# A change to a kernel

A Trainium2 kernel in raw Bass. Each change is traced through the code before it is run; then its result is given, and at the end why.

## The inputs

From the reference program:

~~~python
D_MODEL = 1024
BATCH = 1
SEQ = 256
DEPTH = 2
CTX_LEN = 256
GRID_W = 64
A_HEADS = 4
A_HD = 64
A_VD = 2 * A_HD
A_QK = A_HEADS * 2 * A_HD
A_VW = A_HEADS * A_VD
M_HEADS = 4
M_QK = 64
M_V = 128
M_QKW = M_HEADS * M_QK
M_VW = M_HEADS * M_V
G_HEADS = 4
G_HD = 128
G_W = G_HEADS * G_HD
CONV_K = 5
BRANCH_W = 512
D_FF = 4 * D_MODEL
CHUNK = 64
Q_BLOCK = 128
ROPE_BASE = 10000.0
EPS = 1e-6
IN_SPLITS = (A_QK, A_QK, A_VW,
             M_QKW, M_QKW, M_VW, M_VW, 4 * M_HEADS,
             G_W, G_W, G_W, G_W, 4 * G_HEADS,
             3 * D_MODEL)
D_IN = sum(IN_SPLITS)
kernel_name = 'hybrid_diffattn_mlstm_gdn_dit_trunk'
_drawn_inputs = setup_inputs
def setup_inputs(seed: int = 0) -> dict:
    key = jax.random.key(seed)
    ks = jax.random.split(key, 24)
    f32 = jnp.float32
    def nrm(k, shape, scale):
        return jax.random.normal(k, shape, f32) * scale
    dt = jnp.exp(jax.random.uniform(ks[15], (DEPTH, 2, G_HEADS), f32, math.log(1e-3), math.log(1e-1)))
    return {
        'x': nrm(ks[0], (BATCH, SEQ, D_MODEL), 1.0),
        'c': nrm(ks[1], (BATCH, D_MODEL), 1.0),
        'ctx': nrm(ks[2], (BATCH, CTX_LEN, D_MODEL), 1.0),
        'c_ctx': nrm(ks[3], (D_MODEL,), 1.0),
        'w_ada': nrm(ks[4], (DEPTH, D_MODEL, 6 * D_MODEL), 0.5 * D_MODEL ** -0.5),
        'b_ada': nrm(ks[5], (DEPTH, 6 * D_MODEL), 0.02),
        'norm_gains': 1.0 + nrm(ks[6], (DEPTH, 4, D_MODEL), 0.02),
        'w_in': nrm(ks[7], (DEPTH, D_MODEL, D_IN), D_MODEL ** -0.5),
        'b_in': nrm(ks[8], (DEPTH, D_IN), 0.02),
        'a_lambda': nrm(ks[9], (DEPTH, 4, A_HD), 0.1),
        'a_norm': 1.0 + nrm(ks[10], (DEPTH, A_VD), 0.02),
        'm_fbias': jnp.linspace(3.0, 6.0, M_HEADS, dtype=f32)[None, None, :] + nrm(ks[11], (DEPTH, 2, M_HEADS), 0.1),
        'm_norm': 1.0 + nrm(ks[12], (DEPTH, M_HEADS, M_V), 0.02),
        'g_conv': nrm(ks[13], (DEPTH, CONV_K, 3 * G_W), CONV_K ** -0.5),
        'g_alog': jnp.log(jax.random.uniform(ks[14], (DEPTH, 2, G_HEADS), f32, 1.0, 16.0)),
        'g_dtbias': dt + jnp.log(-jnp.expm1(-dt)),
        'g_norm': 1.0 + nrm(ks[16], (DEPTH, G_HD), 0.02),
        'w_branch': nrm(ks[17], (DEPTH, 3, BRANCH_W, D_MODEL), BRANCH_W ** -0.5),
        'w_out': nrm(ks[18], (DEPTH, D_MODEL, D_MODEL), D_MODEL ** -0.5),
        'w_ff1': nrm(ks[19], (DEPTH, D_MODEL, D_FF), D_MODEL ** -0.5),
        'w_ff2': nrm(ks[20], (DEPTH, D_FF, D_MODEL), D_FF ** -0.5),
    }
def setup_inputs(seed=0):
    import zlib
    import numpy as np
    out = dict(_drawn_inputs(seed))
    spreads = {}
    factors = {'a_lambda': 4.987, 'a_norm': 8.0, 'm_norm': 8.0, 'g_norm': 8.0}
    for name, (base, spread) in spreads.items():
        noise = np.random.default_rng([zlib.crc32(name.encode()), seed]).standard_normal(out[name].shape)
        drawn = base * np.exp(spread * noise) if base else spread * noise
        out[name] = __import__('jax').numpy.asarray(drawn.astype(out[name].dtype))
    for name, factor in factors.items():
        out[name] = (out[name] * factor).astype(out[name].dtype)
    return out
~~~

## The kernel

This version passes the check below. Parts that the changes do not touch are left out, as marked.

~~~python
import math
from contextlib import ExitStack
import numpy as np
import concourse.bass as bass
from concourse import mybir
F32 = mybir.dt.float32
BF16 = mybir.dt.bfloat16
U8 = mybir.dt.uint8
ALU = mybir.AluOpType
ACT = mybir.ActivationFunctionType
AX_X = mybir.AxisListType.X
P = 128
DEPTH, DM, CTX, LAT = 2, 1024, 256, 256
TOK = CTX + LAT
KD = DM // P
NT = TOK // P
HEADS, A_HD, M_QK, M_V, G_HD = 4, 64, 64, 128, 128
CONV_K, D_FF, GRID_W = 5, 4096, 64
FT = D_FF // P
EPS = 1e-6
LEVELS = 7
RING = 4
CW = 2048
# ... lines 24 to 27 left out
B_ADA, R_C = 64, 112
# ... lines 29 to 34 stand in the diff
    ident = np.eye(P, dtype=np.float32)
    tri_f = (k[:, None] <= k[None, :]).astype(np.float32)
# ... lines 37 to 44 left out
    inv_freq = np.float32(10000.0) ** (-np.arange(0, half, 2, dtype=np.float32) / np.float32(half))
    tok = np.arange(LAT)
# ... lines 47 to 59 stand in the diff
        blk = k >> lv
# ... lines 61 to 63 left out
def plan():
    segs, chunks, where, gaps, beside = [], [], {}, {}, {}
    taken = {"act": 0, "dve": 0}
    def chunk(l, kind, i):
        chunks.append([l, kind, i, None])
        return len(chunks) - 1
    def seg(l, kind, i, c, engine, bank=None, evacuated=True):
        n = len(segs)
        if evacuated:
            taken[engine] += 1
        if bank is None:
            bank = len([s for s in segs if s[4] < 2 and s[1] != "ff2"]) % 2
        segs.append((l, kind, i, c, bank,
                     engine if evacuated else None, taken[engine]))
        if c is not None:
            chunks[c][3] = n
        where.setdefault((l, kind), []).append(n)
        return n
    def group(l, kind, engine, order=range(4), bank=None):
        for i in order:
            if i % 2 == 0:
# ... lines 85 to 102 stand in the diff
        count = 0
# ... lines 104 to 127 stand in the diff
                for nb in range(2):
                    bg = chunk(l, "bg", (b, 2 * half + nb))
# ... lines 130 to 133 left out
        for nb in range(4):
# ... lines 135 to 137 left out
        for n in range(16):
            c = chunk(l, "ff1", n)
            for i in range(2):
                seg(l, "ff1", 2 * n + i, c, "act")
        for nb in range(4):
# ... lines 143 to 149 stand in the diff
                 const_f, const_b, const_m, out):
    SEGS, CHUNKS, WHERE, IN_GAP, BESIDE = plan()
    def tokens(l):
        return (0, TOK) if l < DEPTH - 1 else (CTX, LAT)
    with ExitStack() as stack:
        def sb(name, shape, dt=F32):
            return stack.enter_context(nc.sbuf_tensor(name, shape, dt))
# ... lines 157 to 168 stand in the diff
        cm = sb("cm", [P, 2, LEVELS, P], U8)
        ones = sb("ones", [P, P])
        cols1 = sb("cols1", [P, DEPTH, P])
        cols2 = sb("cols2", [P, DEPTH, P])
# ... lines 173 to 177 left out
        xt = sb("xt", [P, KD, TOK])
        ht = sb("ht", [P, KD, TOK])
        ring = sb("ring", [P, RING, CW])
        arena = sb("arena", [P, 19480])
        work = sb("work", [P, 18, 512])
        def part(at, n):
            return arena[:, at:at + n]
        gq = part(0, 2048).rearrange("p (h t) -> p h t", h=4)
        gk = part(2048, 2048).rearrange("p (h t) -> p h t", h=4)
# ... lines 187 to 196 left out
        aq, ak, av = gq, gk, gk_tok
        hidden = part(0, 16384).rearrange("p (f t) -> p f t", f=FT)
        ot_of = {1: part(0, 4096).rearrange("p (k t) -> p k t", k=KD), 3: work[:, 0:8, :]}
# ... lines 200 to 206 left out
        silu_c = sb("silu_c", [P, 2, KD])
        ada = sb("ada", [P, 2, 48, 2])
        mod_scale = sb("mod_scale", [P, 2, KD, 2])
        out_gate = sb("out_gate", [P, 2, KD, 2])
# ... lines 211 to 221 left out
        gstate = sb("gstate", [P, 2, HEADS, G_HD])
        row_buf = sb("row_buf", [P, 8, P])
# ... lines 224 to 230 stand in the diff
        mstate = gstate[:, :, :, :].rearrange("p d h c -> p (d h c)")[:, 0:4 * (M_V + 1)]\
            .rearrange("p (d i c) -> p d i c", d=2, i=2)
        amax = sb("amax", [P, 2, 8])
        post_stat = sb("post_stat", [P, NT, HEADS])
        names = (
# ... lines 236 to 245 stand in the diff
            "ml_small ml_rows ml_exp ml_cols ml_ecol ml_arg ml_decay ml_qk ml_p ml_qb ml_qg ml_kw ml_num "
# ... lines 247 to 251 left out
        S = {n: sem(n) for n in names}
# ... lines 253 to 255 left out
        block = stack.enter_context(nc.Block())
# ... lines 257 to 266 left out
        def compact(a, lv):
            return a.rearrange("p (h b s) -> p h b s", h=HEADS, s=2 ** lv)
        def sofar(counts, l):
# ... lines 270 to 275 stand in the diff
            return WHERE[(l, kind)][i]
        def token_tiles(l):
            t0, n = tokens(l)
# ... lines 279 to 283 left out
        def attn_units(l):
# ... lines 285 to 290 stand in the diff
            return bank[3][:, 129 * i:129 * i + 129]
        @block.sync
        def _(sp):
            sp.dma_start(cf[:, :], const_f).then_inc(S["consts_in"], 16)
# ... lines 295 to 350 left out
        def _(pool):
            steps = [0]
            def link(ins):
                steps[0] += 1
                ins.then_inc(S["pool_step"], 1)
                pool.wait_ge(S["pool_step"], steps[0])
# ... lines 357 to 359 left out
            for l in range(DEPTH):
# ... lines 361 to 364 left out
                pool.dma_start(fdt_bias[:, l, 8:16], flat(g_dtbias[l])).then_inc(S["params_in"], 16)
# ... lines 366 to 378 stand in the diff
# ... lines 379 to 382 left out
                for j in range(8):
                    t0, n = seg_tokens(l, "gq" if j < 4 else "gk")
# ... lines 385 to 392 left out
                for p in range(4):
# ... lines 394 to 399 left out
                    for d in range(2):
                        pool.wait_ge(G[d]["neg"], g + 1)
                        keys = four(gk_tok[:, CHUNK_OF[d][p], :])
                        for tile, at in ((6, 12), (7, 4)):
# ... lines 404 to 409 stand in the diff
# ... lines 410 to 418 left out
# ... lines 419 to 424 stand in the diff
# ... lines 425 to 428 left out
                    nc.gpsimd.tensor_tensor(merged[:, cc, 0:n], merged[:, cc, 0:n], gated[j % 2][:, 0:n],
# ... lines 430 to 439 stand in the diff
            def link(ins):
                steps[0] += 1
                ins.then_inc(S["act_step"], 1)
                act.wait_ge(S["act_step"], steps[0])
# ... lines 444 to 449 stand in the diff
                    return
                act.wait_ge(S["dense_ready"], n + 1)
# ... lines 452 to 460 stand in the diff
# ... lines 461 to 478 left out
                elif kind == "bg":
# ... lines 480 to 483 left out
                    nc.scalar.activation(gate_sig[k % 2][:, 0:tn], ps[:, 0:tn], ACT.Sigmoid,
# ... lines 485 to 498 stand in the diff
            act.wait_ge(S["ones_set"], 1)
            act.wait_ge(S["masks_ready"], 1)
            for l in range(DEPTH):
                act.wait_ge(S["cols_psum"], 2 * l + 1)
                nc.scalar.copy(cols1[:, l, :], bank[2 + 2 * l][:, 0:P]).then_inc(S["cols_ready"], 1)
                act.wait_ge(S["cols_psum"], 2 * l + 2)
                nc.scalar.copy(cols2[:, l, 0:98], bank[3 + 2 * l][:, 0:98]).then_inc(S["cols_ready"], 1)
            act.wait_ge(S["cols_ready"], 4)
            nc.scalar.activation(silu_c[:, :, :].rearrange("p a k -> p (a k)"), cols1[:, 0, R_C:R_C + 16],
                                 ACT.Sigmoid).then_inc(S["csig"], 1)
            for k in range(KD):
                act.wait_ge(S["xtr_psum"], k + 1)
                nc.scalar.copy(xt[:, k, :], bank[4 + k % 4][:, :]).then_inc(S["xtr_ready"], 1)
            act.wait_ge(S["lam_sum"], 1)
            nc.scalar.activation(lam2[:, :, :], lam2[:, :, :], ACT.Exp).then_inc(S["lam_exp"], 1)
# ... lines 514 to 533 stand in the diff
            def modulate(l, which):
# ... lines 535 to 541 stand in the diff
                        cond = 1 if a < CTX else 0
                        last = nc.scalar.activation(ht[:, k, a:a + CTX], work[:, k, a - t0:a - t0 + CTX], ACT.Identity,
                                                    scale=mod_scale[:, s, k, cond:cond + 1],
                                                    bias=ada[:, l % 2, 24 * s + k, cond:cond + 1])
                    last.then_inc(S["h_ready"], 1)
            eps_col = sb("eps_col", [P, 2])
            link(nc.scalar.activation(eps_col[:, 0:1], ones[:, 0:1], ACT.Copy, scale=EPS))
            for l in range(DEPTH):
                if l == 0:
# ... lines 551 to 556 stand in the diff
                nc.scalar.activation(beta[:, :, :], gates[:, :, 24:32], ACT.Exp, scale=-1.0)
                nc.scalar.activation(egate[:, :, :], egate[:, :, :], ACT.Ln, bias=1.0).then_inc(S["gates_exp"], 1)
                def conv_sigmoid(j):
                    t0, n = seg_tokens(l, "gq" if j < 4 else "gk")
# ... lines 561 to 564 left out
                def l2_root(j):
                    t0, n = seg_tokens(l, "gq" if j < 4 else "gk")
# ... lines 567 to 569 left out
# ... lines 570 to 576 stand in the diff
# ... lines 577 to 652 left out
                for k in range(steps_a):
# ... lines 654 to 657 left out
                    for j in range(32 // steps_a // 2 * k, 32 // steps_a // 2 * (k + 1)):
                        dense(l, "bg", [j])
# ... lines 660 to 665 stand in the diff
                norm(l, 2)
# ... lines 667 to 671 left out
        def _(dve):
            steps = [0]
            def link(ins):
                steps[0] += 1
                ins.then_inc(S["dve_step"], 1)
# ... lines 677 to 682 stand in the diff
            def take(n):
# ... lines 684 to 686 left out
# ... lines 687 to 693 stand in the diff
                                                  cols1[:, l, at:at + 2].unsqueeze(2).broadcast_to((P, 2, 2)), ALU.add)
                elif kind == "gate":
                    ins = nc.vector.tensor_tensor(gates[:, :, :], ps[:, 0:128].rearrange("p (t c) -> p t c", t=NT),
# ... lines 697 to 743 left out
            nc.vector.tensor_reduce(lam2[:, :, :], lam_prod, op=ALU.add, axis=AX_X).then_inc(S["lam_sum"], 1)
# ... lines 745 to 754 left out
            def normed(l, which):
                t0, n = (0, TOK) if which == 0 else tokens(l)
                root_to_rstd(l, which)
                for k in range(KD):
                    nc.vector.tensor_tensor(work[:, k, 0:n], xt[:, k, t0:t0 + n], rstd[:, 0:n], ALU.mult)\
                        .then_inc(S["scaled_ready"], 1)
# ... lines 761 to 786 stand in the diff
                two = lambda a: a.unsqueeze(1).broadcast_to((P, NT, a.shape[1]))
# ... lines 788 to 801 left out
                nc.vector.tensor_scalar(nbeta[:, :, :], beta[:, :, :], -1.0, None, ALU.mult).then_inc(S["gates_ready"], 1)
# ... lines 803 to 844 left out
                for p in range(4):
# ... lines 846 to 885 left out
                    for lv in range(1, LEVELS):
# ... lines 887 to 889 left out
                        for d in range(2):
# ... lines 891 to 893 left out
                            if lv < LEVELS - 1:
                                dve.wait_ge(G[d]["t"], (LEVELS - 2) * g + lv)
                                nc.vector.copy_predicated(parity(slot(d, 4), lv, d), mask(1 - d, d),
                                                          compact(bank[4 * d + 3][:, 0:256], lv)).then_inc(G[d]["tout"], 1)
                            dve.wait_ge(G[d]["u"], k)
                            nc.vector.copy_predicated(parity(slot(d, 3), lv, 1 - d), mask(d, 1 - d),
# ... lines 900 to 905 stand in the diff
# ... lines 906 to 960 left out
                for u, (d, t) in enumerate(UNITS):
# ... lines 962 to 986 left out
                    if gives:
# ... lines 988 to 995 left out
                        nc.vector.tensor_tensor(work[:, 1, 256:512], bank[6][:, 0:256], work[:, 0, 256:512], ALU.mult)\
# ... lines 997 to 1002 stand in the diff
# ... lines 1003 to 1024 left out
                    ins.then_inc(S["ml_state"], 1)
                    if gives:
# ... lines 1027 to 1032 stand in the diff
                    dve.wait_ge(S["rope_psum"], n + 1)
                    link(nc.vector.tensor_tensor(dst, dst, cos_t, ALU.mult))
                    link(nc.vector.tensor_tensor(work[:, 4, 0:256], bank[4 + j % 2][:, 0:256], sin_t, ALU.mult))
                    nc.vector.tensor_tensor(dst, dst, work[:, 4, 0:256], ALU.add).then_inc(S["rope_out"], 1)
# ... lines 1037 to 1083 left out
        def _(pe):
# ... lines 1085 to 1093 left out
            def dense(l, kind, idx=None):
                for n in WHERE[(l, kind)] if idx is None else [WHERE[(l, kind)][k] for k in idx]:
                    segment(n)
            def segment(n, start=0, end=4):
                l, kind, i, ch, bk, engine, _ = SEGS[n]
                ps = bank[bk]
# ... lines 1100 to 1106 stand in the diff
                if kind == "ada":
                    for k in range(2 * start, 2 * end):
                        last = mm(ps[0:2, 0:256], silu_c[:, :, k], w[:, k, :], start=k == 0, stop=k == KD - 1)
                elif kind == "adat":
                    evacuated(pe, seg_of(l, "ada", i))
# ... lines 1112 to 1117 stand in the diff
# ... lines 1118 to 1127 left out
                                      start=k == 0, stop=k == KD - 1)
# ... lines 1129 to 1134 stand in the diff
                    b, cc = i
# ... lines 1136 to 1157 left out
                nc.tensor.transpose(bank[2 + 2 * l][:, 0:P], rows1[:, l, :], ident).then_inc(S["cols_psum"], 1)
                nc.tensor.transpose(bank[3 + 2 * l][:, 0:98], rows2[0:98, l, :], ident[0:98, 0:98]).then_inc(S["cols_psum"], 1)
# ... lines 1160 to 1162 left out
            for k in range(KD):
# ... lines 1164 to 1167 left out
                last.then_inc(S["xtr_psum"], 1)
            pe.wait_ge(S["xtr_ready"], KD)
            pe.wait_ge(S["masks_ready"], 1)
# ... lines 1171 to 1189 stand in the diff
                    if j >= 2:
                        pe.wait_ge(S["l2_root"], 8 * l + j - 1)
# ... lines 1192 to 1197 stand in the diff
                    dense(l, "gz", [h])
# ... lines 1199 to 1345 left out
                for u, (d, t) in enumerate(UNITS):
# ... lines 1347 to 1399 left out
# ... lines 1400 to 1405 stand in the diff
                    src = (aq if j < 4 else ak)[:, j % 4, CTX:TOK]
                    if j >= 2:
                        pe.wait_ge(S["rope_out"], 8 * l + j - 1)
                    mm(bank[4 + j % 2][:, 0:LAT], rope_r, src, start=True, stop=True).then_inc(S["rope_psum"], 1)
# ... lines 1410 to 1447 left out
# ... lines 1448 to 1461 stand in the diff
                        last = nc.tensor.transpose(bank[2 + 2 * t + hf][:, q * P:(q + 1) * P],
# ... lines 1463 to 1466 left out
def kernel(**inputs):
# ... lines 1468 to 1476 left out
    for name, a in every:
        arrays[f"in_{name}"] = a
        args.append(nc.dram_tensor(f"in_{name}", a.shape, _mybir.dt.from_np(a.dtype), kind="ExternalInput").ap())
    args.append(nc.dram_tensor("out_0", (1, LAT, DM), F32, kind="ExternalOutput").ap())
# ... lines 1481 to 1483 left out
~~~

## The check

Each version is built for the chip and then run in the instruction-level simulator with its race detector on. The run must end, and the outputs must be finite and agree with the reference within bounds. A version can fail by a data race, a semaphore race, a deadlock, NaN or inf, wrong values, a read of memory that it has not written, or a refusal by the build. The simulator fills memory that was never written with NaN and refuses most reads of bytes that still belong to an earlier tile.

## Change 1, to the kernel above

~~~diff
--- before.py
+++ after.py
@@ -29,6 +29,7 @@
 R_GAIN, R_CONV, R_AN, R_MN, R_GN = 0, 32, 92, 93, 97
 UNITS = [(0, 0), (1, 1), (0, 1), (1, 0), (0, 2), (1, 3), (0, 3), (1, 2)]
 FIRST_VISIT = {0, 1, 4, 5}
+ADA_NOW = 8
 GAPS = 2 * (LEVELS - 1)
 def shape_constants():
     k = np.arange(P)
@@ -47,13 +48,11 @@
     row, col = (tok // GRID_W).astype(np.float32), (tok % GRID_W).astype(np.float32)
     ar, ac = row[:, None] * inv_freq, col[:, None] * inv_freq
     ang = np.concatenate([ar, ar, ac, ac] * 2, axis=-1).T.astype(np.float32)
-    sel = np.zeros((P, HEADS, P), np.float32)
     selp = np.zeros((P, 2, P), np.float32)
     for h in range(HEADS):
-        sel[h, h, :] = 1.0
         selp[h, h // 2, 64 * (h % 2):64 * (h % 2) + 64] = 1.0
     f = np.concatenate([ident, tri_f, tri_b, rope, np.cos(ang), np.sin(ang),
-                        sel.reshape(P, -1), selp.reshape(P, -1)], axis=1).astype(np.float32)
+                        selp.reshape(P, -1)], axis=1).astype(np.float32)
     b = np.stack([ident, (1 - tri_f) * -1e30, (1 - tri_b) * -1e30], axis=1).astype(np.float32)
     m = np.zeros((P, 2, LEVELS, P), np.float32)
     for lv in range(LEVELS):
@@ -85,18 +84,20 @@
                 group.chunk = chunk(l, kind, i // 2)
             n = seg(l, kind, i, group.chunk, engine, bank)
         return n
-    def modulation(l, n, banks=(None, None)):
-        got = [seg(l, "ada", n, chunk(l, "ada", n), "act", banks[0])]
-        if n > 0:
-            got.append(seg(l, "adat", n - 1, None, "dve", banks[1]))
-        return got
+    def columns(block, bank=None):
+        l, n, c = block
+        return seg(l, "adam", n, c, "dve", bank)
+    block = None
     for l in range(DEPTH):
         if l == 0:
-            for n in range(24):
-                modulation(l, n)
-            seg(l, "adat", 23, None, "dve")
+            for n in range(ADA_NOW):
+                seg(l, "ada", n, chunk(l, "ada", n), "act")
+                if n > 0:
+                    seg(l, "adat", n - 1, None, "dve")
+            seg(l, "adat", ADA_NOW - 1, None, "dve")
+        group(l, "gq", "act", [0])
         seg(l, "gate", 0, None, "dve")
-        group(l, "gq", "act")
+        group(l, "gq", "act", [1, 2, 3])
         group(l, "gk", "act")
         group(l, "gv", "act")
         group(l, "gz", "dve")
@@ -104,24 +105,25 @@
         for p in range(4):
             pieces = []
             for q in range(4):
+                if block is not None:
+                    pieces.append([(columns(block, 2 + 4 * (count % 2)), 0, 4)])
+                    count += 1
+                n = ADA_NOW + 4 * p + q
+                block = (l, n, chunk(l, "ada", n))
                 if q < 3:
                     kind, i = (("mqk", "mv", "mo")[(3 * p + q) // 4], (3 * p + q) % 4)
                     n = group(l, kind, "act" if kind == "mo" else "dve", [i], 2 + 4 * (count % 2))
                     count += 1
                     pieces += [[(n, k, k + 1)] for k in range(4)]
-                if l + 1 < DEPTH:
-                    got = modulation(l + 1, 4 * p + q, (2 + 4 * (count % 2), 2 + 4 * ((count + 1) % 2)))
-                    count += len(got)
-                    pieces += [[(got[0], 0, 2)], [(got[0], 2, 4)] + [(n, 0, 4) for n in got[1:]]]
             for x in range(GAPS):
                 gaps[(l, p, x)] = sum(pieces[x * len(pieces) // GAPS:(x + 1) * len(pieces) // GAPS], [])
         for u in range(8):
-            beside[(l, u)] = [group(l, ("aq", "ak", "av")[m // 4], "dve", [m % 4])
-                              for m in range(12 * u // 8, 12 * (u + 1) // 8)]
-            if l + 1 < DEPTH:
-                beside[(l, u)] += modulation(l + 1, 16 + u)
-                if u == 7:
-                    beside[(l, u)].append(seg(l + 1, "adat", 23, None, "dve"))
+            beside[(l, u)] = [columns(block)] if block is not None else []
+            block = (l + 1, u, chunk(l + 1, "ada", u)) if l + 1 < DEPTH else None
+            beside[(l, u)] += [group(l, ("aq", "ak", "av")[m // 4], "dve", [m % 4])
+                               for m in range(12 * u // 8, 12 * (u + 1) // 8)]
+        beside[(l, 8)] = [columns(block)] if block is not None else []
+        block = None
         for b in (2, 1, 0):
             for half in range(2):
                 wb = chunk(l, "wb", (b, half))
@@ -143,7 +145,7 @@
             for kc in range(4):
                 c = chunk(l, "ff2", (nb, kc))
                 for i in range(2):
-                    seg(l, "ff2", (nb, kc, i), c, "act", bank=2 + (2 * nb + i) % 6, evacuated=kc == 3)
+                    seg(l, "ff2", (nb, kc, i), c, "act", bank=2 + (2 * nb + i) % 5, evacuated=kc == 3)
     return segs, chunks, where, gaps, beside
 def hybrid_trunk(nc, x, c, ctx, c_ctx, w_ada, b_ada, norm_gains, w_in, b_in, a_lambda, a_norm,
                  m_fbias, m_norm, g_conv, g_alog, g_dtbias, g_norm, w_branch, w_out, w_ff1, w_ff2,
@@ -157,12 +159,12 @@
         def sem(name):
             return stack.enter_context(nc.semaphore(name))
         bank = [stack.enter_context(nc.psum_tensor(f"bank{i}", [P, 512], F32)) for i in range(8)]
-        cf = sb("cf", [P, 4 * P + 2 * LAT + 6 * P])
+        cf = sb("cf", [P, 4 * P + 2 * LAT + 2 * P])
         ident, tri = cf[:, 0:P], [cf[:, P:2 * P], cf[:, 2 * P:3 * P]]
         rope_r = cf[:, 3 * P:4 * P]
         cos_t, sin_t = cf[:, 512:768], cf[:, 768:1024]
-        sel = [cf[0:4, 1024 + h * P:1024 + (h + 1) * P] for h in range(HEADS)]
-        selp = [cf[0:4, 1536 + i * P:1536 + (i + 1) * P] for i in range(2)]
+        sel = [cf[0:4, h:h + 1].broadcast_to((HEADS, P)) for h in range(HEADS)]
+        selp = [cf[0:4, 1024 + i * P:1024 + (i + 1) * P] for i in range(2)]
         cb = sb("cb", [P, 3, P], BF16)
         ident_b = cb[:, 0, :]
         mask_b = [cb[:, 1 + d, :].unsqueeze(1).broadcast_to((P, HEADS, P)) for d in range(2)]
@@ -224,7 +226,9 @@
         mrow = row_buf[0:4, :, :]
         grow = [mrow[:, 4 * d:4 * d + 3, :] for d in range(2)]
         rstd = row_buf[:, 0:4, :].rearrange("p a c -> p (a c)")
-        ada_rows = sb("ada_rows", [2, 2, 256])
+        ada_sums = sb("ada_sums", [P, 2, 2, 256])
+        ada_product = sb("ada_product", [P, 256])
+        ada_rows = ada_sums[0:2, :, 0, :]
         mmax = sb("mmax", [4, 2])
         mcol = sb("mcol", [P, 16])
         mden = sb("mden", [P, 8])
@@ -236,10 +240,10 @@
             "consts_in params_in rows_in x_in chunk_in0 chunk_in1 chunk_in2 chunk_in3 gatew_in out_stored "
             "ones_set masks_ready pads_set states_zero "
             "dense_ready taken_act taken_dve act_step dve_step pool_step "
-            "vbias_in cols_psum cols_ready csig silu_ready ada_ready "
-            "xtr_psum xtr_ready lam_sum lam_exp lam_ready "
-            "sq_ready sq_used norm_sum norm_root rstd_ready scaled_ready h_ready "
-            "gates_z gates_exp gates_ready gate_segment_done "
+            "vbias_in cols_psum cols_ready csig silu_ready ada_latents ada_context ada_ready "
+            "xtr_psum xtr_ready lam_sum lam_exp "
+            "sq_ready sq_used norm_root scaled_ready h_ready res_scaled res_odd "
+            "gates_z gates_exp gates_ready "
             "conv_done conv_sig conv_out vt_psum vt_out l2_sq l2_sum l2_root l2_out kt_psum kt_out "
             "gz_sig "
             "slots_set "
@@ -270,6 +274,17 @@
             return sum(counts[:l])
         def evacuated(eng, n):
             eng.wait_ge(S["taken_" + SEGS[n][5]], SEGS[n][6])
+        ADA_SEGS = [n for n in range(len(SEGS)) if SEGS[n][1] == "adam"]
+        def modulation_block(eng, l, n):
+            m = [SEGS[s][0::2][:2] == (l, n) for s in ADA_SEGS].index(True)
+            c = SEGS[ADA_SEGS[m]][3]
+            eng.wait_ge(S[f"chunk_in{c % RING}"], 16 * (c // RING + 1))
+            eng.wait_ge(S["dense_ready"], (ADA_SEGS[m - 2] if m >= 2 else seg_of(0, "adat", ADA_NOW - 1)) + 1)
+            return m, ring[:, c % RING, :].rearrange("p (k n) -> p k n", k=KD)
+        def last_columns(l, now):
+            if l == 0:
+                return seg_of(l, "adat") if now else seg_of(l, "adam")
+            return seg_of(l, "adam", ADA_NOW - 1 if now else -1)
         def completed(fill):
             return [n for n, _, to in fill if to == 4]
         def seg_of(l, kind, i=-1):
@@ -285,6 +300,9 @@
             return sum(4 * len(token_tiles(k)) for k in range(l))
         def norm_count(l, which):
             return 4 * l + which
+        def residual_done(eng, n):
+            eng.wait_ge(S["res_ready"], n * KD // 2)
+            eng.wait_ge(S["res_odd"], n * KD // 2)
         def scaled_count(l, which):
             return 2 * KD * l + KD * (which // 2)
         def mlstm_c(i):
@@ -366,13 +384,24 @@
                 pool.dma_start(alog[:, l, :], flat(g_alog[l])).then_inc(S["params_in"], 16)
                 pool.dma_start(lamv[:, l, :, :].rearrange("p a b -> p (a b)"), flat(a_lambda[l])).then_inc(S["params_in"], 16)
             pool.wait_ge(S["consts_in"], 16 * 3)
+            pool.wait_ge(S["silu_ready"], 1)
+            def modulation_sum(l, n):
+                m, w = modulation_block(pool, l, n)
+                acc = ada_sums[:, m % 2, 1, :]
+                link(nc.gpsimd.tensor_scalar(acc, w[:, 0, :], silu_c[:, 1, 0:1], None, ALU.mult))
+                for k in range(1, KD):
+                    link(nc.gpsimd.tensor_scalar(ada_product[:, :], w[:, k, :], silu_c[:, 1, k:k + 1], None, ALU.mult))
+                    ins = nc.gpsimd.tensor_tensor(acc, acc, ada_product[:, :], ALU.add)
+                    if k < KD - 1:
+                        link(ins)
+                ins.then_inc(S["ada_context"], 1)
             for l in range(DEPTH):
                 if l > 0:
                     evacuated(pool, seg_of(l - 1, "av"))
                 for a, at in ((0, M_VC), (1, A_V)):
                     pool.dma_start(v_bias[:, a, :], b_in[l, at:at + 512].partition_broadcast(P)).then_inc(S["vbias_in"], 16)
                 if l > 0:
-                    pool.wait_ge(S["res_ready"], 2 * l * KD)
+                    residual_done(pool, 2 * l)
                 for r in range(3):
                     for s in range(2):
                         nc.gpsimd.memset(raw[:, r, s, 0:2], 0.0)
@@ -404,6 +433,8 @@
                             nc.gpsimd.tensor_tensor(four(slot(d, tile)), keys,
                                                     gecol[d][:, at:at + 4].unsqueeze(2).broadcast_to((P, 4, P)), ALU.mult)\
                                 .then_inc(G[d]["ke"], 1)
+                    for n in range(ADA_NOW + 4 * p, ADA_NOW + 4 * p + 4):
+                        modulation_sum(l, n)
                 def post_squares(b):
                     for j, t in enumerate(token_tiles(l)):
                         n = post_count(l, b) + j
@@ -419,6 +450,9 @@
                         nc.gpsimd.tensor_tensor(work[:, 8 + j % 2, :], oacc[:, t, :], oacc[:, t, :],
                                                 ALU.mult).then_inc(S["post_sq"], 1)
                 post_squares(2)
+                if l + 1 < DEPTH:
+                    for n in range(ADA_NOW):
+                        modulation_sum(l + 1, n)
                 post_squares(1)
                 t0, n = tokens(l)
                 for j in range(16):
@@ -430,10 +464,18 @@
                                             ALU.add).then_inc(S["y_ready"], 1)
                     if cc == 7:
                         pool.wait_ge(S["y_ready"], 16 * l + j + 1)
+                def residual_odd(which):
+                    t0, n = tokens(l)
+                    for k in range(1, KD, 2):
+                        pool.wait_ge(S["res_scaled"], KD * (2 * l + which // 2) + k + 1)
+                        nc.gpsimd.tensor_tensor(xt[:, k, t0:t0 + n], xt[:, k, t0:t0 + n], ot_of[which][:, k, 0:n],
+                                                ALU.add).then_inc(S["res_odd"], 1)
+                residual_odd(1)
                 for f in range(FT):
                     evacuated(pool, seg_of(l, "ff1", f))
                     nc.gpsimd.tensor_tensor(hidden[:, f, 0:n], work[:, 8 + f % 2, 0:n], work[:, 8 + f % 2, 0:n],
                                             ALU.mult).then_inc(S["hid_ready"], 1)
+                residual_odd(3)
         @block.scalar
         def _(act):
             steps = [0]
@@ -444,6 +486,15 @@
             def dense(l, kind, idx=None):
                 for n in WHERE[(l, kind)] if idx is None else [WHERE[(l, kind)][k] for k in idx]:
                     take(n)
+            def sublayer_out(l, which, k, ps, n):
+                m = KD * norm_count(l, which) + k
+                act.wait_ge(S["sq_used"], m - 1)
+                nc.scalar.activation(work[:, 8 + k % 2, 0:n], ps[:, 0:n], ACT.Square).then_inc(S["sq_ready"], 1)
+                for a in range(0, n, CTX):
+                    cond = 1 if a + tokens(l)[0] < CTX else 0
+                    ins = nc.scalar.activation(ot_of[which][:, k, a:a + CTX], ps[:, a:a + CTX], ACT.Identity,
+                                               scale=out_gate[:, which // 2, k, cond:cond + 1])
+                ins.then_inc(S["taken_act"], 1)
             def take(n):
                 l, kind, i, _, bk, engine, o = SEGS[n]
                 if engine != "act" and kind != "gz":
@@ -452,9 +503,8 @@
                 ps = bank[bk]
                 t0, tn = seg_tokens(l, kind)
                 if kind == "ada":
-                    if 24 * l + i >= 2:
-                        k = 24 * l + i - 2
-                        act.wait_ge(S["dense_ready"], seg_of(k // 24, "adat", k % 24) + 1)
+                    if i >= 2:
+                        act.wait_ge(S["dense_ready"], seg_of(l, "adat", i - 2) + 1)
                     nc.scalar.copy(ada_rows[:, i % 2, :], ps[0:2, 0:256]).then_inc(S["taken_act"], 1)
                 elif kind in ("gq", "gk", "gv"):
                     j = {"gq": 0, "gk": 4, "gv": 8}[kind] + i
@@ -485,14 +535,16 @@
                                          bias=cols1[:, l, B_BG + 8 * b + cc:B_BG + 8 * b + cc + 1])\
                         .then_inc(S["taken_act"], 1)
                 elif kind == "wo":
-                    nc.scalar.copy(ot_of[1][:, i, 0:tn], ps[:, 0:tn]).then_inc(S["taken_act"], 1)
+                    sublayer_out(l, 1, i, ps, tn)
                 elif kind == "ff1":
                     if FT * l + i >= 2:
                         act.wait_ge(S["hid_ready"], FT * l + i - 1)
                     nc.scalar.activation(work[:, 8 + i % 2, 0:tn], ps[:, 0:tn], ACT.Relu).then_inc(S["taken_act"], 1)
                 elif kind == "ff2" and engine == "act":
                     nb, _, q = i
-                    nc.scalar.copy(ot_of[3][:, 2 * nb + q, 0:tn], ps[:, 0:tn]).then_inc(S["taken_act"], 1)
+                    if 2 * nb + q == 0:
+                        act.wait_ge(S["hid_ready"], FT * (l + 1))
+                    sublayer_out(l, 3, 2 * nb + q, ps, tn)
             def prev_gz(l, i, back):
                 k = 4 * l + i - back
                 return seg_of(k // 4, "gz", k % 4)
@@ -514,20 +566,18 @@
             def norm(l, which):
                 t0, n = (0, TOK) if which == 0 else tokens(l)
                 q = norm_count(l, which)
-                for k in range(KD):
-                    if which in (0, 2):
-                        src = xt[:, k, t0:t0 + n]
-                        if which == 0 and l == 0:
-                            act.wait_ge(S["xtr_ready"], KD)
-                        elif k == 0:
-                            act.wait_ge(S["res_ready"], KD * (2 * l + which // 2))
+                for k in range(KD) if which in (0, 2) else ():
+                    if which == 0 and l == 0:
+                        act.wait_ge(S["xtr_ready"], KD)
                     else:
-                        src = ot_of[which][:, k, 0:n]
-                        if k == 0:
-                            evacuated(act, seg_of(l, "wo" if which == 1 else "ff2"))
+                        before = 2 * l + which // 2 - 1
+                        if k % 2 == 0:
+                            act.wait_ge(S["res_ready"], before * KD // 2 + k // 2 + 1)
+                        else:
+                            act.wait_ge(S["res_odd"], before * KD // 2 + k // 2 + 1)
                     if KD * q + k >= 2:
                         act.wait_ge(S["sq_used"], KD * q + k - 1)
-                    nc.scalar.activation(work[:, 8 + k % 2, 0:n], src, ACT.Square).then_inc(S["sq_ready"], 1)
+                    nc.scalar.activation(work[:, 8 + k % 2, 0:n], xt[:, k, t0:t0 + n], ACT.Square).then_inc(S["sq_ready"], 1)
                 act.wait_ge(S["sq_used"], KD * q + KD)
                 nc.scalar.activation(rstd[:, 0:n], bank[7][:, 0:n], ACT.Sqrt, bias=eps_col[:, 0:1],
                                      scale=1.0 / DM).then_inc(S["norm_root"], 1)
@@ -535,7 +585,9 @@
                 t0, n = (0, TOK) if which == 0 else tokens(l)
                 s = which // 2
                 if which == 0:
-                    act.wait_ge(S["ada_ready"], l + 1)
+                    act.wait_ge(S["ada_ready"], 2 * l + 1)
+                else:
+                    act.wait_ge(S["ada_ready"], 2 * l + 2)
                 for k in range(KD):
                     act.wait_ge(S["scaled_ready"], scaled_count(l, which) + k + 1)
                     for a in range(t0, t0 + n, CTX):
@@ -551,6 +603,7 @@
                     dense(l, "ada")
                 norm(l, 0)
                 modulate(l, 0)
+                dense(l, "gq", [0])
                 act.wait_ge(S["gates_z"], l + 1)
                 link(nc.scalar.activation(egate[:, :, :], egate[:, :, :], ACT.Exp, scale=-1.0))
                 nc.scalar.activation(coef[:, 8:16], alog[:, l, :], ACT.Exp)
@@ -570,7 +623,8 @@
                     nc.scalar.activation(work[:, 12 + j % 2, 0:n], bank[6 + j % 2][:, 0:n], ACT.Sqrt,
                                          bias=eps_col[:, 0:1]).then_inc(S["l2_root"], 1)
                 for j in range(12):
-                    dense(l, ("gq", "gk", "gv")[j // 4], [j % 4])
+                    if j > 0:
+                        dense(l, ("gq", "gk", "gv")[j // 4], [j % 4])
                     if j >= 1:
                         conv_sigmoid(j - 1)
                     if j >= 4:
@@ -660,6 +714,7 @@
                     act.wait_ge(S["at_wt"], g + 1)
                     nc.scalar.copy(work[:, 4 * (g % 2) + 3, 0:nk], bank[4][:, 0:nk]).then_inc(S["at_wtout"], 1)
                 post_roots(0)
+                act.wait_ge(S["ada_ready"], 2 * l + 2)
                 dense(l, "bg", range(16, 24))
                 dense(l, "wo")
                 norm(l, 1)
@@ -677,6 +732,19 @@
                 dve.wait_ge(S["dve_step"], steps[0])
             four = lambda a: a.rearrange("p (h c) -> p h c", h=4)
             wide = lambda a, n=P: a.unsqueeze(2).broadcast_to((P, 4, n))
+            def modulation_sum(l, n, start=0, end=KD):
+                m, w = modulation_block(dve, l, n)
+                acc = ada_sums[:, m % 2, 0, :]
+                for k in range(start, end):
+                    if k == 0:
+                        ins = nc.vector.tensor_scalar(acc, w[:, k, :], silu_c[:, 0, k:k + 1], None, ALU.mult)
+                    else:
+                        ins = nc.vector.scalar_tensor_tensor(out=acc, in0=w[:, k, :], scalar=silu_c[:, 0, k:k + 1],
+                                                             in1=acc, op0=ALU.mult, op1=ALU.add)
+                    if k < KD - 1:
+                        link(ins)
+                    else:
+                        ins.then_inc(S["ada_latents"], 1)
             def dense(l, kind, idx=None):
                 for n in WHERE[(l, kind)] if idx is None else [WHERE[(l, kind)][k] for k in idx]:
                     take(n)
@@ -687,7 +755,7 @@
                 dve.wait_ge(S["dense_ready"], n + 1)
                 ps = bank[bk]
                 t0, tn = seg_tokens(l, kind)
-                if kind == "adat":
+                if kind in ("adat", "adam"):
                     at = B_ADA + 2 * i
                     ins = nc.vector.tensor_tensor(ada[:, l % 2, 2 * i:2 * i + 2, :],
                                                   ps[:, 0:4].rearrange("p (j a) -> p j a", a=2),
@@ -761,26 +829,27 @@
             def residual(l, which):
                 t0, n = tokens(l)
                 root_to_rstd(l, which)
+                evacuated(dve, seg_of(l, "wo" if which == 1 else "ff2"))
                 ot = ot_of[which]
+                done = KD * (2 * l + which // 2)
                 for k in range(KD):
-                    for a in range(0, n, CTX):
-                        cond = 1 if a + t0 < CTX else 0
-                        link(nc.vector.scalar_tensor_tensor(out=ot[:, k, a:a + CTX], in0=ot[:, k, a:a + CTX],
-                                                            scalar=out_gate[:, which // 2, k, cond:cond + 1],
-                                                            in1=rstd[:, a:a + CTX], op0=ALU.mult, op1=ALU.mult))
-                    nc.vector.tensor_tensor(xt[:, k, t0:t0 + n], xt[:, k, t0:t0 + n], ot[:, k, 0:n], ALU.add)\
-                        .then_inc(S["res_ready"], 1)
-                dve.wait_ge(S["res_ready"], KD * (2 * l + which // 2 + 1))
+                    nc.vector.tensor_tensor(ot[:, k, 0:n], ot[:, k, 0:n], rstd[:, 0:n], ALU.mult).then_inc(S["res_scaled"], 1)
+                    if k % 2 == 1:
+                        dve.wait_ge(S["res_scaled"], done + k)
+                        nc.vector.tensor_tensor(xt[:, k - 1, t0:t0 + n], xt[:, k - 1, t0:t0 + n], ot[:, k - 1, 0:n], ALU.add)\
+                            .then_inc(S["res_ready"], 1)
+                residual_done(dve, 2 * l + which // 2 + 1)
             for l in range(DEPTH):
+                def gain(k):
+                    return cols2[:, l, R_GAIN + 8 * k:R_GAIN + 8 * k + 8].unsqueeze(2).broadcast_to((P, KD, 2))
+                def scale_columns(s):
+                    link(nc.vector.tensor_scalar(mod_scale[:, s, :, :], ada[:, l % 2, 24 * s + 8:24 * s + 16, :], 1.0, None,
+                                                 ALU.add))
+                    return nc.vector.tensor_tensor(mod_scale[:, s, :, :], mod_scale[:, s, :, :], gain(2 * s), ALU.mult)
                 if l == 0:
                     dense(l, "adat")
-                evacuated(dve, seg_of(l, "adat"))
-                for s in range(2):
-                    gain = lambda r: cols2[:, l, R_GAIN + 8 * r:R_GAIN + 8 * r + 8].unsqueeze(2).broadcast_to((P, KD, 2))
-                    link(nc.vector.tensor_scalar(mod_scale[:, s, :, :], ada[:, l % 2, 24 * s + 8:24 * s + 16, :], 1.0, None, ALU.add))
-                    link(nc.vector.tensor_tensor(mod_scale[:, s, :, :], mod_scale[:, s, :, :], gain(2 * s), ALU.mult))
-                    ins = nc.vector.tensor_tensor(out_gate[:, s, :, :], ada[:, l % 2, 24 * s + 16:24 * s + 24, :], gain(2 * s + 1), ALU.mult)
-                ins.then_inc(S["ada_ready"], 1)
+                evacuated(dve, last_columns(l, True))
+                scale_columns(0).then_inc(S["ada_ready"], 1)
                 normed(l, 0)
                 dense(l, "gate")
                 evacuated(dve, seg_of(l, "gate"))
@@ -900,6 +969,8 @@
                                                       compact(bank[4 * d + 1][:, 0:256], lv)).then_inc(G[d]["uout"], 1)
                         for n in completed(IN_GAP[(l, p, 2 * lv - 1)]):
                             take(n)
+                        for z in range(4 * (lv - 1), 4 * lv, 2):
+                            modulation_sum(l, ADA_NOW + 4 * p + z // 6, 4 * (z % 6) // 3, 4 * (z % 6 + 2) // 3)
                     for d in range(2):
                         t = CHUNK_OF[d][p]
                         dve.wait_ge(G[d]["v"], g + 1)
@@ -997,6 +1068,8 @@
                             .then_inc(S["ml_p"], 1)
                     for n in BESIDE[(l, u)]:
                         take(n)
+                    if l + 1 < DEPTH:
+                        modulation_sum(l + 1, u)
                     if gives:
                         dve.wait_ge(S["ml_num"], o)
                         num = [bank[4 + 2 * i][:, 0:258].rearrange("p (h c) -> p h c", h=2) for i in range(2)]
@@ -1027,6 +1100,13 @@
                         dve.wait_ge(S["ml_h"], 2 * o)
                     dve.wait_ge(S["ml_state"], g + 1)
                 post(1)
+                evacuated(dve, last_columns(l, False))
+                for s in range(2):
+                    link(nc.vector.tensor_tensor(out_gate[:, s, :, :], ada[:, l % 2, 24 * s + 16:24 * s + 24, :],
+                                                 gain(2 * s + 1), ALU.mult))
+                scale_columns(1).then_inc(S["ada_ready"], 1)
+                for n in BESIDE[(l, 8)]:
+                    take(n)
                 for j in range(8):
                     dst = (aq if j < 4 else ak)[:, j % 4, CTX:TOK]
                     n = 8 * l + j
@@ -1100,7 +1180,7 @@
                 t0, tn = seg_tokens(l, kind)
                 if start == 0:
                     bank_free(n)
-                if ch is not None:
+                if ch is not None and kind != "adam":
                     chunk_arrived(ch)
                     k_of = 4 if kind == "by" else 8
                     w = ring[:, ch % RING, :].rearrange("p (k n) -> p k n", k=k_of)
@@ -1112,6 +1192,14 @@
                     for q in range(2):
                         last = mm(ps[:, 2 * q:2 * q + 2], ada_rows[:, i % 2, q * P:(q + 1) * P], ident[0:2, 0:2],
                                   start=True, stop=True)
+                elif kind == "adam":
+                    m = sum(SEGS[k][1] == "adam" for k in range(n))
+                    pe.wait_ge(S["ada_latents"], m + 1)
+                    pe.wait_ge(S["ada_context"], m + 1)
+                    for q in range(2):
+                        for a in range(2):
+                            last = mm(ps[:, 2 * q + a:2 * q + a + 1], ada_sums[:, m % 2, a, q * P:(q + 1) * P], ones[:, 0:1],
+                                      start=True, stop=True)
                 elif kind == "gate":
                     pe.wait_ge(S["gatew_in"], 32 * (l + 1))
                     for t in range(NT):
@@ -1129,6 +1217,8 @@
                 elif kind in ("gq", "gk", "gv", "gz", "mqk", "mo", "aq", "ak", "bg", "ff1"):
                     q = (i[1] if kind == "bg" else i) % 2
                     for k in range(2 * start, 2 * end):
+                        if i == 0 and kind in ("gq", "ff1"):
+                            pe.wait_ge(S["h_ready"], 2 * KD * l + (KD if kind == "ff1" else 0) + k + 1)
                         last = mm(ps[:, 0:tn], w[:, k, q * P:(q + 1) * P], ht[:, k, t0:t0 + tn],
                                   start=k == 0, stop=k == KD - 1)
                 elif kind == "by":
@@ -1171,19 +1261,19 @@
             pe.wait_ge(S["silu_ready"], 1)
             pe.wait_ge(S["ones_set"], 1)
             def norm(l, which):
-                t0, n = (0, TOK) if which == 0 else tokens(l)
-                q = norm_count(l, which)
                 for k in range(KD):
-                    pe.wait_ge(S["sq_ready"], KD * q + k + 1)
-                    mm(bank[7][:, 0:n], ones[:, :], work[:, 8 + k % 2, 0:n], start=k == 0, stop=k == KD - 1)\
-                        .then_inc(S["sq_used"], 1)
+                    norm_sum(l, which, k)
+            def norm_sum(l, which, k):
+                n = TOK if which == 0 else tokens(l)[1]
+                m = KD * norm_count(l, which) + k
+                pe.wait_ge(S["sq_ready"], m + 1)
+                mm(bank[7][:, 0:n], ones[:, :], work[:, 8 + k % 2, 0:n], start=k == 0, stop=k == KD - 1)\
+                    .then_inc(S["sq_used"], 1)
             for l in range(DEPTH):
                 if l == 0:
-                    for n in range(WHERE[(0, "gate")][0]):
+                    for n in range(WHERE[(0, "gq")][0]):
                         segment(n)
                 norm(l, 0)
-                pe.wait_ge(S["h_ready"], 2 * KD * l + KD)
-                dense(l, "gate")
                 def l2_sum(j):
                     n = seg_tokens(l, "gq" if j < 4 else "gk")[1]
                     pe.wait_ge(S["l2_sq"], 8 * l + j + 1)
@@ -1192,6 +1282,8 @@
                     mm(bank[6 + j % 2][:, 0:n], ones[:, :], work[:, 10 + j % 2, 0:n], start=True, stop=True).then_inc(S["l2_sum"], 1)
                 for j in range(12):
                     dense(l, ("gq", "gk", "gv")[j // 4], [j % 4])
+                    if j == 0:
+                        dense(l, "gate")
                     if 3 <= j < 11:
                         l2_sum(j - 3)
                 for h in range(4):
@@ -1400,6 +1492,8 @@
                     if gives:
                         pe.wait_ge(S["ml_h"], 2 * o)
                 post(1)
+                for n in BESIDE[(l, 8)]:
+                    segment(n)
                 evacuated(pe, seg_of(l, "ak"))
                 evacuated(pe, seg_of(l, "av"))
                 for j in range(8):
@@ -1448,14 +1542,20 @@
                 for j in range(16, 24):
                     dense(l, "bg", [j])
                     dense(l, "by", [j])
-                dense(l, "wo")
-                norm(l, 1)
+                for k in range(KD):
+                    dense(l, "wo", [k])
+                    if k > 0:
+                        norm_sum(l, 1, k - 1)
+                norm_sum(l, 1, KD - 1)
                 norm(l, 2)
-                pe.wait_ge(S["h_ready"], 2 * KD * l + 2 * KD)
                 dense(l, "ff1")
-                dense(l, "ff2")
-                norm(l, 3)
-            pe.wait_ge(S["res_ready"], 2 * DEPTH * KD)
+                for n in range(32):
+                    dense(l, "ff2", [n])
+                    if n >= 8 and n % 8 < 2:
+                        norm_sum(l, 3, 2 * (n // 8 - 1) + n % 8)
+                norm_sum(l, 3, KD - 2)
+                norm_sum(l, 3, KD - 1)
+            residual_done(pe, 2 * DEPTH)
             for t in range(2):
                 for hf in range(2):
                     for q in range(4):
~~~

### Trace

1. Hunks in order.
 - `ADA_NOW = 8`; `sel` leaves `const_f`, and `cf` narrows.
 - `plan()`: ada blocks 0..7 of layer 0 stay dense, and every other block becomes an "adam" segment with an earlier chunk. The gap pieces, `beside` and a new `beside[(l, 8)]` change, and gq 0 precedes gate.
 - ff2 banks use `% 5`.
 - Buffers: `ada_sums`, `ada_product`; `ada_rows` becomes a view.
 - Semaphores `ada_latents`, `ada_context`, `res_scaled`, `res_odd` are added; helpers `modulation_block`, `last_columns`, `residual_done` are added.
 - Pool: `modulation_sum`, `residual_odd`.
 - ACT: `sublayer_out` fuses evacuation, square and gate; norm, modulate and gq 0 order change.
 - DVE: `modulation_sum`, `residual`, `scale_columns`, sums inside the `lv` loop and the unit loop.
 - PE: "adam" matmuls, per-k `h_ready` waits, `norm_sum` interleaved with wo and ff2.

2. Constants. `f` is now 128*4 + 256*2 + 256 = 1280 columns, and `cf` is 4*128 + 512 + 256 = 1280. `selp` starts at 1024, after `sin_t` ends at 1024. `sel[h]` is column h of `ident` in rows 0..3, broadcast to 128: one in row h and zero elsewhere, the old `sel` values. This closes on the identity matrix.

3. Space. `cf` loses 2048 B per partition. `ada_sums` takes 4096 B, `ada_product` 1024 B, and the old `ada_rows` gave back 2048 B. Net growth is 1024 B. Several allocations are left out, so no total can be formed; the growth is small.

4. Operands of "adam". The stationary operand is `ada_sums[:, m % 2, a, q*P:(q+1)*P]`, [128,128]; the moving operand is `ones[:, 0:1]`; the output is one fp32 column `2*q + a`. The four matmuls have `start=True` in one bank. The Trainium skill's PSUM page says such a start clears bits, not data, over the bank; none of the four accumulates, so the columns survive. The sum over partitions of `w[p,k,n] * silu_c[p,a,k]` is the modulation product. Values are right.

5. Are the old `ada_rows` readers ordered before the first sums? For m < 2, `modulation_block` waits for `seg_of(0, "adat", ADA_NOW - 1) + 1`, the last transpose. For m >= 2 it waits for the adam of m - 2, which read the same half. Both halves close on `dense_ready`.

6. Pieces for l = 0, p = 0. `block` is None on entry.
 - q = 0: no adam; group gives pieces 0..3; `block` becomes block 8.
 - q = 1: piece 4 is adam(8); group gives 5..8; `block` is 9.
 - q = 2: piece 9 is adam(9); group gives 10..13.
 - q = 3: piece 14 is adam(10); no group.
 Total 15 pieces over GAPS = 12. Gap x holds `pieces[x*15//12:(x+1)*15//12]`: x=0 [0], x=1 [1], x=2 [2], x=3 [3,4], x=4 [5], x=7 [8,9], x=11 [13,14]. So adam(8) is in gap 3.

7. Does the vector engine have block 8's sum before it takes adam(8)? The printed order inside `for lv in range(1, LEVELS)` is first `for n in completed(IN_GAP[(l, p, 2 * lv - 1)]): take(n)`, then `for z in range(4 * (lv - 1), 4 * lv, 2): modulation_sum(...)`.
 - lv = 1: takes from gap 1; then z = 0 covers k 0..2 (end exclusive: 8//3 = 2) and z = 2 covers k 2..5, both of block 8.
 - lv = 2: gap 2*2-1 = 3 is taken first, then z = 4 covers k 5..8 and z = 6 starts block 9.
 Block 8 is therefore complete only at z = 4, in lv = 2, after the takes of gap 3. `ada_latents` is incremented only when `k == KD - 1`, that is at k = 7 in z = 4.

8. What does that take need? adam(8) is entered as `(columns(...), 0, 4)`, so `completed` includes it. Its engine is "dve", so the vector `take` handles it and runs `dve.wait_ge(S["dense_ready"], n + 1)`. `dense_ready` counts segments in tensor-engine order. The tensor engine's adam branch has m = 0 and `pe.wait_ge(S["ada_latents"], m + 1)`, which needs 1. No other printed line increments `ada_latents`.
 The cycle is: vector waits on `dense_ready` for adam(8); tensor waits on `ada_latents` >= 1; that increment stands later in the vector stream, after the wait. Later segments cannot push `dense_ready` past the adam, since the tensor engine is blocked in order before it.

9. Could another placement of the vector loop break the cycle? Lines 887 to 889 are left out and may hold the takes for gap 2*lv - 2, but gap 3 is named by the printed `2 * lv - 1` with lv = 2. The `z` loop shares the indentation of the take loop and follows it. Nothing printed completes block 8 earlier. The gpsimd half does not matter: `ada_context` may reach 1, and `ada_latents` still stays at 0.

10. The other placements, for comparison. In p = 0, adam(9) is in gap 7 (lv = 4), while block 9's sum ends at z = 10 in lv = 3; adam(10) is in gap 11 (lv = 6), and its sum ends at z = 16 in lv = 5. In p = 1 there are 16 pieces, with adam at 0, 5, 10 and 15 in gaps 0, 4, 8 and 11; block 12 ends in lv = 2, before gap 4, which belongs to lv = 3. These hold. Only the first passage, having 15 pieces rather than 16, puts its first adam one gap too early. Layer 1 resets `block = None` and would repeat it.

11. Ring supply. At q = 0 the chunk for block 8 is made before the mqk chunk, and its release is adam(8). Chunk order is ada 8, mqk 0/1, ada 9, ada 10, then the chunk for mqk 2. Only that fifth one needs adam(8) to be done, and it comes after it in segment order. The ring adds no independent stall.

12. Earlier changed places on the way there. gq 0 comes before gate in `plan()`, on PE and on ACT alike. `h_ready` waits use k + 1 for gq 0, and in-order issue covers the later uses. `last_columns(0, True)` is adat 7, covering columns 0..15, which includes the scale columns 8..15 read by `scale_columns(0)`. All these close before the `lv` loop.

13. Later places, briefly. ff2 moves to banks 2..6, so bank 7 is free for the interleaved `norm_sum`. Residual totals give four adds per engine per sublayer, matching `n * KD // 2`. `modulation_sum(l + 1, u)` in unit u precedes `columns` in unit u + 1, so that placement holds.

14. Weighing. Steps 6 to 8 give a circular wait in the first passage of layer 0, independent of timing, and no earlier fault was found in the printed code. The remaining doubt is the unseen space total and the left-out lines around the take loop. The forecast is a hang at adam(8): the vector engine waits in lv = 2 for a segment whose tensor-engine input it would finish just after that wait.

Verdict before the run: it deadlocks (chance of passing: 4 in 100).

### Result

The version deadlocked.

~~~text
DeadlockException: Deadlock detected!
simulate(): machine quiescent with 28 timeline(s) still parked — deadlock:
  core 0 I-118: parked on SemWait { wait: SyncWait { sync_type: semaphore, id: 114, ant_name: Some("dense_ready"), wait_mode: sem_ge_imm, wait_value: Some(35), wait_reg: None }, receive_overhead_ns: 0 }
  core 0 I-2445: parked on SemWait { wait: SyncWait { sync_type: semaphore, id: 209, ant_name: Some("gd_m_forward"), wait_mode: sem_ge_imm, wait_value: Some(3), wait_reg: None }, receive_overhead_ns: 8 }
  core 0 I-4231: parked on SemWait { wait: SyncWait { sync_type: semaphore, id: 114, ant_name: Some("dense_ready"), wait_mode: sem_ge_imm, wait_value: Some(35), wait_reg: None }, receive_overhead_ns: 7 }
[cut]
~~~

## Trying a fix

Step 8 found it. Counting segments puts `adam` block 8 at index 34, so the `dense_ready` target of 35 is its `n + 1`; I-4231 is likely the vector take, in a message that is cut. A repair can complete the sum before gap 3's take; swapping the loops does so.

~~~diff
--- before.py
+++ after.py
@@ -968,8 +968,8 @@
                             nc.vector.copy_predicated(parity(slot(d, 3), lv, 1 - d), mask(d, 1 - d),
                                                       compact(bank[4 * d + 1][:, 0:256], lv)).then_inc(G[d]["uout"], 1)
+                        for z in range(4 * (lv - 1), 4 * lv, 2):
+                            modulation_sum(l, ADA_NOW + 4 * p + z // 6, 4 * (z % 6) // 3, 4 * (z % 6 + 2) // 3)
                         for n in completed(IN_GAP[(l, p, 2 * lv - 1)]):
                             take(n)
-                        for z in range(4 * (lv - 1), 4 * lv, 2):
-                            modulation_sum(l, ADA_NOW + 4 * p + z // 6, 4 * (z % 6) // 3, 4 * (z % 6 + 2) // 3)
                     for d in range(2):
                         t = CHUNK_OF[d][p]
~~~

At lv = 2 the sum of block 8 now increments `ada_latents` before the vector engine waits for its segment, in both layers. Sums that begin at lv 1, 2, 4 and 5 need only `adam` segments and ring slots released in the same or earlier gaps, so no new circle appears. Sizes and counts stay. The risk is a race or wrong value in the reordered residual, norm or unit code, which the run never reached. Chance of passing: 72 in 100.

The patched version passed the check.

The run confirms, in the simulator and not on a chip, that the swap removes the circular wait and that residual, norm and unit code pass. It is a cure and keeps the whole change. It gives up the old order, in which the odd gap's takes preceded that level's slices. Delaying block 8's piece in `plan()` would be another place to mend. The forecast's "norm or unit code, which the run never reached" is too wide: `norm(0, 0)` precedes the `lv` loop. Its "need only `adam` segments" is not exact either: in layer 0 the sums of blocks 8 and 9 have m < 2 and wait for the last `adat` segment, which comes before the loop.

## Why change 1 failed

A wait cannot be met when what would meet it depends, directly or through another engine, on an increment placed behind the wait in the stream that it blocks. Here the wait is on `dense_ready`, the engine between is the tensor engine, and the increment is that of `ada_latents`. Before the change the `ada` segments took their operand from `silu_c` and the ring, so no take in the `lv` loop depended on a sum made later in that loop. A chip would hang too: the Trainium skill's debugging page names unsatisfiable semaphore waits as a cause of hangs.

The trace in hindsight. The verdict was right. Step 7 decided it by unrolling `lv` and `z`, and step 8 closed the cycle; both hold. Step 9 rested in part on left-out lines around the takes for even gaps, and the failing run fits it. The patched version's pass bears out steps 11 and 13 for the simulator, and it settles the space doubt left in steps 3 and 14.

To carry over. When a change splits one engine's work into slices between its own waits, find for each wait the slice that must already be finished, in every pass that has its own placement. The first pass may be shorter than the rest, and its placement may then shift by a slot.
